# A change to a kernel

A Trainium2 kernel in raw Bass. Each change is traced through the code before it is run; then its result is given, and at the end why.

## The inputs

From the reference program:

~~~python
D_MODEL = 1024
BATCH = 1
SEQ = 256
DEPTH = 2
N_META = 16
A_HEADS = 8
A_HEAD_DIM = 64
KV_LATENT = 128
IDX_HEADS = 8
IDX_DIM = 64
TOPK_MAX = 256
Q_BLOCK = 128
R_HEADS = 4
R_QK_DIM = 64
R_V_DIM = 128
R_CHUNK = 128
ROPE_BASE = 10000.0
N_EXPERTS = 64
N_GROUPS = 8
TOP_GROUPS = 4
TOP_K = 8
D_EXPERT = 256
D_SHARED = 256
ROUTE_SCALE = 2.5
MOE_BLOCK = 128
DN_ALPHA = (2 * DEPTH) ** 0.25
DN_BETA = (8 * DEPTH) ** -0.25
EPS = 1e-6
IN_COLS = (A_HEADS * A_HEAD_DIM, KV_LATENT, IDX_HEADS * IDX_DIM, IDX_DIM, IDX_HEADS,
           R_HEADS * R_QK_DIM, R_HEADS * R_QK_DIM, R_HEADS * R_V_DIM, R_HEADS * R_V_DIM)
D_IN = sum(IN_COLS)
SPLIT_POINTS = tuple(int(v) for v in np.cumsum(IN_COLS)[:-1])
V_COL_START = SPLIT_POINTS[6]
V_COL_END = SPLIT_POINTS[7]
MIX_WIDTH = A_HEADS * A_HEAD_DIM + R_HEADS * R_V_DIM
kernel_name = "hymba_dsa_retnet_deepnorm_moe"
_drawn_inputs = setup_inputs
def setup_inputs(seed: int = 0) -> dict:
    key = jax.random.key(seed)
    ks = jax.random.split(key, 24)
    L = DEPTH
    def nrm(k, shape, scale):
        return jax.random.normal(k, shape, jnp.float32) * scale
    x = nrm(ks[0], (BATCH, SEQ, D_MODEL), 1.0)
    meta_tokens = nrm(ks[1], (N_META, D_MODEL), 1.0)
    w_in = nrm(ks[2], (L, D_MODEL, D_IN), D_MODEL ** -0.5)
    w_in = w_in.at[:, :, V_COL_START:V_COL_END].multiply(DN_BETA)
    w_uk = nrm(ks[3], (L, A_HEADS, A_HEAD_DIM, KV_LATENT), KV_LATENT ** -0.5)
    w_uv = nrm(ks[4], (L, A_HEADS, KV_LATENT, A_HEAD_DIM), KV_LATENT ** -0.5 * DN_BETA)
    kv_norm_w = 1.0 + nrm(ks[5], (L, KV_LATENT), 0.02)
    ret_norm_w = 1.0 + nrm(ks[6], (L, R_HEADS * R_V_DIM), 0.02)
    w_o = nrm(ks[7], (L, MIX_WIDTH, D_MODEL), MIX_WIDTH ** -0.5 * DN_BETA)
    ln1_g = 1.0 + nrm(ks[8], (L, D_MODEL), 0.02)
    ln1_b = nrm(ks[9], (L, D_MODEL), 0.02)
    w_router = nrm(ks[10], (L, D_MODEL, N_EXPERTS), D_MODEL ** -0.5)
    router_bias = nrm(ks[11], (L, N_EXPERTS), 0.01)
    w_gate = nrm(ks[12], (L, N_EXPERTS, D_MODEL, D_EXPERT), D_MODEL ** -0.5)
    w_up = nrm(ks[13], (L, N_EXPERTS, D_MODEL, D_EXPERT), D_MODEL ** -0.5)
    w_down = nrm(ks[14], (L, N_EXPERTS, D_EXPERT, D_MODEL), D_EXPERT ** -0.5 * DN_BETA)
    ws_gate = nrm(ks[15], (L, D_MODEL, D_SHARED), D_MODEL ** -0.5)
    ws_up = nrm(ks[16], (L, D_MODEL, D_SHARED), D_MODEL ** -0.5)
    ws_down = nrm(ks[17], (L, D_SHARED, D_MODEL), D_SHARED ** -0.5 * DN_BETA)
    ln2_g = 1.0 + nrm(ks[18], (L, D_MODEL), 0.02)
    ln2_b = nrm(ks[19], (L, D_MODEL), 0.02)
    return {"x": x, "meta_tokens": meta_tokens, "w_in": w_in, "w_uk": w_uk, "w_uv": w_uv,
            "kv_norm_w": kv_norm_w, "ret_norm_w": ret_norm_w, "w_o": w_o,
            "ln1_g": ln1_g, "ln1_b": ln1_b, "w_router": w_router, "router_bias": router_bias,
            "w_gate": w_gate, "w_up": w_up, "w_down": w_down,
            "ws_gate": ws_gate, "ws_up": ws_up, "ws_down": ws_down,
            "ln2_g": ln2_g, "ln2_b": ln2_b}
def setup_inputs(seed=0):
    import zlib
    import numpy as np
    out = dict(_drawn_inputs(seed))
    spreads = {}
    factors = {'kv_norm_w': 8.0, 'ret_norm_w': 3.068}
    for name, (base, spread) in spreads.items():
        noise = np.random.default_rng([zlib.crc32(name.encode()), seed]).standard_normal(out[name].shape)
        drawn = base * np.exp(spread * noise) if base else spread * noise
        out[name] = __import__('jax').numpy.asarray(drawn.astype(out[name].dtype))
    for name, factor in factors.items():
        out[name] = (out[name] * factor).astype(out[name].dtype)
    return out
~~~

## The kernel

This version passes the check below. Parts that the changes do not touch are left out, as marked.

~~~python
from contextlib import ExitStack
import numpy as np
import concourse.bass as bass
from concourse import mybir
F32 = mybir.dt.float32
I32 = mybir.dt.int32
ALU = mybir.AluOpType
ACT = mybir.ActivationFunctionType
AX = mybir.AxisListType.X
D = 1024
SEQ = 256
DEPTH = 2
META = 16
T = META + SEQ
# ... lines 15 to 17 left out
R_HEADS, R_QK, R_V = 4, 64, 128
E, GROUPS, TOP_GROUPS = 64, 8, 4
F = 256
EPS = 1e-6
ALPHA = (2 * DEPTH) ** 0.25
ROUTE_SCALE = 2.5
KC = D // 128
CHUNKS = [(0, 16), (16, 128), (144, 128)]
# ... lines 26 to 29 left out
PAIRS = E // 2
# ... lines 31 to 33 left out
XG = 4 * ROW
FAR = 4096.0
NEG = -1e30
TAKEN = -3e38
# ... lines 38 to 41 left out
QUERIES = [[0, 1, 2], [1, 2]]
FIRST = [0, META]
# ... lines 44 to 62 left out
FILL = [{2: ("qk2", 0, 4), 4: ("qk2", 4, 8), 6: ("qk0", 0, 8), 8: ("g1", 0, 4), 10: ("g1", 4, 8), 12: ("g2", 0, 4),
# ... lines 64 to 72 left out
NORMS = [(0, 0), (0, 1), (1, 0), (1, 1)]
NORM_ORDER = dict(TURN_ORDER)
NORM_ORDER[(1, 1)] = [1, 2]
NORM = dict(zip(NORMS, tally([NORM_ORDER[i] for i in NORMS])))
# ... lines 77 to 81 left out
OUT_BANKS = [(7,), (2, 3), (0, 1)]
SUM_BANKS = [(4,), (0, 1), (2, 3)]
EXTRA_SUMS = [EXTRA * len(row) for row in SUM_ORDER]
SCORED = [3, 5]
# ... lines 86 to 103 left out
def shape_constants():
# ... lines 105 to 109 left out
    for n, (t0, w) in enumerate(CHUNKS):
# ... lines 111 to 114 left out
    ahead = np.arange(T)[None, :] - p[:, None]
# ... lines 116 to 122 left out
    c["tri"] = np.tile((np.arange(8)[None, :] < np.arange(8)[:, None]).reshape(1, 64), (128, 1))
# ... lines 124 to 126 left out
def decoder_kernel(nc, a, out):
    ctx = ExitStack()
    with ctx:
        def sb(name, shape, dt=F32):
            return ctx.enter_context(nc.sbuf_tensor(name, shape, dt))
        def sem(name):
            return ctx.enter_context(nc.semaphore(name))
        def per_layer(name):
            return [sem(f"{name}_{l}") for l in range(DEPTH)]
        bank = [ctx.enter_context(nc.psum_tensor(f"bank{i}", [128, 512], F32)) for i in range(8)]
        ring = sb("ring", [128, 6, 4096])
        const = sb("const", [128, N_CONST])
        ROWS_AT, FEATURES_AT, REGION_AT, REGION = 0, 3 * D, 3 * D + KC * T, 15232
# ... lines 140 to 142 left out
        hT = arena[:, FEATURES_AT:REGION_AT].rearrange("p (k t) -> p k t", k=KC)
# ... lines 144 to 152 left out
        rbias = sb("rbias", [128, E])
# ... lines 154 to 170 left out
        best8 = sb("best8", [128, 8])
# ... lines 172 to 204 left out
        mo = carve([("xg", 2 * XG), ("xgT", 2 * 1024), ("slot7", 2048), ("selg", 2 * T), ("left", T),
                    ("gates", 192), ("logitT", T), ("score", 192),
                    ("biased", 192), ("best2", 192), ("grp", 24),
                    ("gt", 192), ("eq", 192), ("rank", 24), ("picked", 192), ("chosen", 192), ("tmp", 192),
                    ("gsum", 3), ("ginv", 3), ("cmax", 1), ("hid0", 256), ("quads", 256)])
# ... lines 210 to 228 left out
        gates = mo["gates"].rearrange("p (c e) -> p c e", c=3)
        rows3 = {n: mo[n].rearrange("p (c e) -> p c e", c=3)
                 for n in ("score", "biased", "best2", "grp", "rank", "picked", "chosen", "tmp")}
        cube = {n: mo[n].rearrange("p (c g e) -> p c g e", c=3, g=8) for n in ("best2", "gt", "eq", "biased")}
# ... lines 233 to 235 left out
        wsgu = region[:, 2 * XG:2 * XG + 4096].rearrange("p (k n) -> p k n", k=KC)
        rank_i = sb("rank_i", [128, 4 * PAIRS], I32)
# ... lines 238 to 256 left out
        small_moe = sem("small_moe")
# ... lines 258 to 316 left out
        h_ready_tok = sem("h_ready_tok")
# ... lines 318 to 325 left out
        router_copied = sem("router_copied")
        router_done = sem("router_done")
        score_ready = sem("score_ready")
# ... lines 329 to 334 stand in the diff
        quads_ready = per_layer("quads_ready")
        list_turned = per_layer("list_turned")
        ids_ready = per_layer("ids_ready")
        idf_ready = per_layer("idf_ready")
# ... lines 339 to 380 left out
        def meta_quads(b, cols, rows=META):
# ... lines 382 to 384 left out
        def _(sp):
            def load_in(l, s, k0=0, k1=KC, arrived=None):
                src = w_in_v[l:l + 1, :, k0:k1, IN_COLS[s][0]:IN_COLS[s][1]].rearrange("l p k n -> (l p) k n")
                sp.dma_start(in_slot(s)[:, k0:k1, :], src).then_inc(arrived or w_in_in[s], 16)
# ... lines 389 to 406 left out
            def load_next_in(l, rounds, skipped=False):
                for s in range(6):
                    used, per = ((gates_used[l - 1], 1), (gu_done[l - 1], 1), (y_done[l - 1], 2))[s % 3]
                    sp.wait_ge(used, per * (rounds * PAIRS + PAIRS - 1 + s // 3))
# ... lines 411 to 430 left out
            for l in range(DEPTH):
# ... lines 432 to 446 left out
                sp.dma_start(wsgu[:, :, 0:F], wsg_v[l:l + 1].rearrange("l p (k n) -> (l p) k n", k=KC)).then_inc(ws_gate_up_in, 16)
                sp.dma_start(wsgu[:, :, F:2 * F], wsu_v[l:l + 1].rearrange("l p (k n) -> (l p) k n", k=KC)).then_inc(ws_gate_up_in, 16)
# ... lines 449 to 454 left out
                sp.wait_ge(h_ready_tok, NORM[(l, 0)][2])
                load_part(l, 2, 2, 0)
                sp.wait_ge(gates_ready, l + 1)
                for n in QUERIES[l]:
                    t0, w = CHUNKS[n]
# ... lines 460 to 466 stand in the diff
                sp.wait_ge(h_stored, (48, 80)[l])
                sp.wait_ge(gathered[0][l], 64)
                load_part(l, 2, 2, 2)
                hold_here(sp, count_ready, l + 1)
                most = sp.value_load(count_i[0:1, 0:1], min_val=0, max_val=T)
                def load_pairs(r):
                    with sp.Fori(1, PAIRS // 3) as i:
                        for group in range(3):
                            for part in range(3):
                                load_part(l, i * 3 + group, group, part, r * PAIRS + i * 3 + group - 2)
                    for p in range(PAIRS - 2, PAIRS):
                        for part in range(3):
                            load_part(l, p, p % 3, part, r * PAIRS + p - 2)
                load_pairs(0)
                with sp.If(most > CAP):
                    with sp.Fori(1, ROUNDS) as r:
                        for p in range(3):
                            for part in range(3):
                                load_part(l, p, p, part, r * PAIRS)
# ... lines 486 to 496 left out
        def _(pe):
            ident = k["ident"]
            mm = pe.matmul
            def turn_h(event, n):
# ... lines 501 to 504 left out
                else:
                    pe.wait_ge(xhat_act, NORM[event][n])
# ... lines 507 to 509 left out
                for half, b in enumerate(TURN_BANKS[event][n]):
                    per = KC if n == 0 else 4
                    for j in range(per):
                        last = pe.transpose(bank[b][:, j * w:(j + 1) * w], rows[:, half * 4 + j, :], ident[0:w, 0:w])
                    last.then_inc(hT_turned, 1)
            def features_ready(event, n):
                if n:
                    pe.wait_ge(hT_act, FEATURE_ACT[event][n])
                pe.wait_ge(hT_dve, FEATURE_DVE[event][n])
# ... lines 519 to 529 stand in the diff
                    for q, o in enumerate(meta_quads(SUM_BANKS[0][0], 256)):
                        last = mm(o, selg[:, u, 0:META], y_sb[:, u, q * 256:(q + 1) * 256], start=False, stop=stop,
                                  skip_group_check=True)
                else:
                    t0, w = CHUNKS[n]
                    last = mm(bank[SUM_BANKS[n][half]][0:w, :], selg[:, u, t0:t0 + w], y_sb[:, u, half * 512:(half + 1) * 512],
                              start=False, stop=stop, skip_group_check=True)
                return last
            def round_(l, r, shared_piece=None):
                def pair(p, u, group, turn, opens=False):
# ... lines 540 to 545 left out
                    for part in range(2):
                        if part == 1:
                            pe.wait_ge(slot_in[base + 1], arrived)
                        w = slot(base + part).rearrange("p e (k f) -> p e k f", k=KC)
                        for kk in range(KC):
                            for e in range(2):
                                last = mm(bank[5][64 * e:64 * e + 64, part * F:(part + 1) * F],
                                          xgT[:, u, kk, 64 * e:64 * e + 64], w[:, e, kk, :],
                                          start=(kk == 0), stop=(kk == KC - 1))
                        last.then_inc((gates_used[l], gu_done[l])[part], 1)
# ... lines 556 to 601 left out
            for l in range(DEPTH):
                before = "start" if l == 0 else (l - 1, 1)
                lo = FIRST[l]
# ... lines 605 to 700 left out
                def logits(m):
# ... lines 702 to 710 left out
                    mm(bank[2 + m % 2][:, 0:KEYS[n]], q, ckvT[:, 0:KEYS[n]], start=True, stop=True).then_inc(logits_done, 1)
# ... lines 712 to 720 left out
                def out_latent(at, group, members):
                    n, cols = jobs[members[0]][0], 128 * len(members)
# ... lines 723 to 740 left out
                for m in range(len(jobs) + 4):
# ... lines 742 to 750 left out
                    if m in FILL[l]:
                        name, k0, k1 = FILL[l][m]
# ... lines 753 to 843 left out
                pe.wait_ge(small_moe, l * 32 + 32)
                wr3 = wr[:, :].rearrange("p (k e) -> p k e", k=KC)
                def router(t0, t1):
                    for kk in range(KC):
                        last = mm(bank[4][0:E, t0:t1], wr3[:, kk, :], hT[:, kk, t0:t1], start=(kk == 0), stop=(kk == KC - 1))
                    last.then_inc(router_sums, 1)
                def turn_scores(ns, part):
                    pe.wait_ge(router_copied, l * 2 + part + 1)
                    for n in ns:
# ... lines 853 to 863 stand in the diff
                                          wsgu[:, kk, q * 128:(q + 1) * 128], start=(kk == 0), stop=(kk == KC - 1))
                    if k1 == KC:
                        last.then_inc(shared_done, 1)
                def turn_hidden(n):
# ... lines 868 to 870 left out
                    for j in range(2):
                        last = pe.transpose(b[:, c0 + j * w:c0 + (j + 1) * w], hidden[n][0:w, j * 128:(j + 1) * 128], ident[0:w, 0:w])
                    last.then_inc(hid_turned, 1)
                if l == 0:
                    features_ready((l, 0), 0)
# ... lines 876 to 902 stand in the diff
                    t0, w = CHUNKS[n]
                    if n == 0:
                        for q, o in enumerate(meta_quads(SUM_BANKS[0][0], 256)):
                            last = mm(o, k["alpha"][0:w, 0:w], h_tok[0:w, 0, q * 256:(q + 1) * 256], start=True, stop=False,
                                      skip_group_check=True)
                    else:
                        for half, b in enumerate(SUM_BANKS[n]):
                            last = mm(bank[b][:, :], k["alpha"], h_tok[:, n, half * 512:(half + 1) * 512], start=True, stop=False,
                                      skip_group_check=True)
                    return last
                def shared_down(n, pieces):
                    t0, w = CHUNKS[n]
                    pe.wait_ge(shared_ready, SHARED[l][n])
                    for at in pieces:
# ... lines 917 to 921 left out
                        for o, c0, cols in parts:
                            last = mm(o, hsT[:, j, t0:t0 + w], wsd[:, j, c0:c0 + cols], start=False, stop=False,
                                      skip_group_check=True)
                    return last
                pe.wait_ge(h_ready_tok, NORM[(l, 0)][2])
# ... lines 927 to 930 left out
                pe.wait_ge(score_ready, SCORED[l])
# ... lines 932 to 943 left out
                pe.wait_ge(shared_ready, SHARED[l][QUERIES[l][0] if l == 0 else 2])
# ... lines 945 to 960 left out
        def _(act):
            def copy(o, i, s):
                act.activation(o, i, ACT.Copy).then_inc(s, 1)
            def rows_to_features(event, n):
# ... lines 965 to 967 left out
                if event == "start":
                    copy(hT[:, 0:4, t0:t0 + w], b[:, 0:4 * w].rearrange("p (k t) -> p k t", k=4), hT_act)
                    return
                l, ph = event
                for kk in range(4):
                    last = act.activation(hT[:, kk, t0:t0 + w], b[:, kk * w:(kk + 1) * w], ACT.Identity,
                                          scale=ln_gT[:, ph, l, kk:kk + 1], bias=ln_bT[:, ph, l, kk:kk + 1])
                last.then_inc(hT_act, 1)
            def normalise(l, ph, n):
                act.wait_ge(ln_shift_ready, NORM[(l, ph)][n])
# ... lines 978 to 982 left out
                elif ph == 0:
                    last = act.activation(xhat[ph][0:w, 0, :], h_tok[0:w, 0, :], ACT.Identity, scale=scale, bias=bias)
                else:
# ... lines 986 to 992 stand in the diff
                    if ph == 1:
                        normalise(l, ph, n)
# ... lines 995 to 1000 stand in the diff
                if order[-1]:
                    rows_to_features((l, ph), order[-1])
            def round_(l, r):
                def two_pairs(i, first=False, final=False):
                    for u in range(2):
# ... lines 1006 to 1009 left out
                        act.activation(mo["sg"], bank[5][:, 0:F], ACT.Sigmoid).then_inc(sig_ready[l], 1)
# ... lines 1011 to 1017 left out
                with act.Fori(1, PAIRS // 2 - 1) as i:
                    two_pairs(i)
                two_pairs(PAIRS // 2 - 1, final=True)
            rows_to_features("start", 1)
            rows_to_features("start", 2)
            for l in range(DEPTH):
                lo = FIRST[l]
# ... lines 1025 to 1049 left out
                if l:
                    act.wait_ge(h_ready_tok, NORM[(l - 1, 1)][0])
# ... lines 1052 to 1113 left out
                def gate_sigmoid(n):
                    w, cols = (CHUNKS[n][1], 4 * R_V) if n else (128, R_V)
# ... lines 1116 to 1118 left out
                    act.activation(sg_tmp[0:w, 0:cols], gate[0:w, n, 0:cols], ACT.Sigmoid).then_inc(gate_sig, 1)
                act.wait_ge(index_added, l * 16 + 16)
                gate_sigmoid(RET_ORDER[l][0])
                for b in range(4):
                    act.wait_ge(out_a_done, l * 4 + b + 1)
                    copy(mixT[b][:, lo:T], bank[OUT_A_BANK[b]][:, 0:T - lo], out_a_ready)
# ... lines 1125 to 1131 left out
                def router_rows(t0, t1, part):
                    act.wait_ge(router_sums, l * 2 + part + 1)
                    copy(mo["logitT"][0:E, t0:t1], bank[4][0:E, t0:t1], router_copied)
                def scores(ns, part):
                    act.wait_ge(router_done, l * 2 + part + 1)
                    act.wait_ge(moe_clear, l + 1)
# ... lines 1138 to 1145 stand in the diff
                act.activation(mo["xg"], const[:, 0:2 * XG], ACT.Copy, scale=0.0).then_inc(rows_clear, 1)
                def shared_gate(n):
                    act.wait_ge(h_ready_tok, NORM[(l, 0)][1])
                    act.wait_ge(shared_done, SHARED[l][n])
                    w = CHUNKS[n][1]
                    if n:
                        act.activation(hidden[n], bank[7 - n][:, 0:F], ACT.Sigmoid).then_inc(shared_sig, 1)
# ... lines 1153 to 1176 left out
        def _(dve):
            steps = [0]
            def step(ins):
                steps[0] += 1
                ins.then_inc(dve_step, 1)
            def after_steps():
                dve.wait_ge(dve_step, steps[0])
# ... lines 1184 to 1206 left out
            def part_stats(l, ph, n, half):
                w = CHUNKS[n][1]
                dve.wait_ge(mix_done if ph == 0 else sums_done, (MIXED if ph == 0 else SUMMED)[l][(n, half)])
                if n == 0:
                    quads = meta_quads((OUT_BANKS if ph == 0 else SUM_BANKS)[0][0], 256)
# ... lines 1212 to 1229 left out
            def close_stats(l, ph, n):
# ... lines 1231 to 1235 left out
                dve.tensor_scalar(ln_var[0:w, n:n + 1], ln_mv[0:w, n, 1:2], EPS, None, ALU.add).then_inc(ln_var_ready, 1)
# ... lines 1237 to 1240 left out
            def shift(l, ph, n):
                w = CHUNKS[n][1]
                dve.wait_ge(ln_rstd_ready, NORM[(l, ph)][n])
# ... lines 1244 to 1249 left out
            def finish(l, ph, n):
                w = CHUNKS[n][1]
                dve.wait_ge(ln_par_in, (2 * l + ph + 1) * 32)
                dve.wait_ge(xhat_act, NORM[(l, ph)][n])
# ... lines 1254 to 1257 left out
                dve.tensor_tensor(h_tok[0:w, n, :], h_tok[0:w, n, :], ln_par[0:w, 1, :], ALU.add).then_inc(h_ready_tok, 1)
# ... lines 1259 to 1290 left out
            def last_norm(l):
                def centre(n):
                    dve.wait_ge(ln_par_in, (2 * l + 2) * 32)
                    for half, b in enumerate(SUM_BANKS[n]):
                        cols = slice(half * 512, (half + 1) * 512)
                        step(dve.scalar_tensor_tensor(xhat[1][:, n, cols], bank[b][:, :], ln_mv[:, n, 0:1], ln_par[:, 0, cols],
                                                      ALU.subtract, ALU.mult))
                def scale(n):
                    dve.wait_ge(ln_rstd_ready, NORM[(l, 1)][n])
                    after_steps()
                    dve.scalar_tensor_tensor(h_tok[:, n, :], xhat[1][:, n, :], ln_rstd[:, n:n + 1], ln_par[:, 1, :],
                                             ALU.mult, ALU.add).then_inc(out_ready, 1)
# ... lines 1303 to 1308 left out
            def make_lists(l, r, j0=0, j1=CAP // 8):
                left = mo["left"][0:64, FIRST[l]:T]
                for j in range(j0, j1):
                    eight = mo["list"][0:64, 8 * j:8 * j + 8]
                    dve.max(eight, left).then_inc(list_step[l], 1)
# ... lines 1314 to 1322 stand in the diff
                    dve.match_replace(left, eight, left, 0.0).then_inc(list_step[l], 1)
                    dve.wait_ge(list_step[l], 2 * j + 2)
            def repeat_lists(l, r):
                dve.wait_ge(list_step[l], r * (CAP // 4) + CAP // 4)
                dve.tensor_copy(mo["quads"][0:64, :].rearrange("p (h q s) -> p h q s", h=2, q=4),
# ... lines 1328 to 1336 stand in the diff
                def turned(q, u, arrived, first=False):
                    dve.wait_ge(gathered[u][l], r * 1024 + arrived * 64)
                    if not first:
# ... lines 1340 to 1344 left out
                def read_gate(q, u):
                    dve.scalar_tensor_tensor(mo["gpair"].rearrange("p (b e) -> p b e", b=4),
                                             xg[:, u, :, bass.ds(QUARTER + q * 2, 2)], 1.0,
                                             k["half"].rearrange("p (b e) -> p b e", b=4), ALU.mult, ALU.mult,
# ... lines 1349 to 1363 left out
                def two_pairs(i, first=False, final=False):
                    for u in range(2):
# ... lines 1366 to 1372 left out
                        dve.tensor_scalar(selg[:, u, lo:T], k["iota_t"][:, lo:T], mo["idf"][:, bass.ds(p, 1)],
                                          mo["gsel"][:, u:u + 1], ALU.is_equal, ALU.mult).then_inc(selg_ready[l], 1)
                        dve.wait_ge(sig_ready[l], r * 32 + p + 1)
                        dve.tensor_tensor(mo["ha"], mo["sg"], bank[5][:, 0:F], ALU.mult).then_inc(ha_ready[l], 1)
# ... lines 1377 to 1380 left out
                        dve.tensor_tensor(mo["h"], mo["ha"], bank[5][:, F:2 * F], ALU.mult).then_inc(h_ready[l], 1)
                        dve.wait_ge(ht_done[l], r * 32 + p + 1)
                        dve.tensor_copy(mo["h2"], bank[7][:, 0:F]).then_inc(ht_ready[l], 1)
# ... lines 1384 to 1392 left out
            for l in range(DEPTH):
                lo = FIRST[l]
# ... lines 1395 to 1399 left out
                dve.tensor_scalar(wi[:, 1:3, :], bank[6][:, 72:216].rearrange("p (c n) -> p c n", c=2)[:, :, 64:72],
                                  I_HEADS ** -0.5, None, ALU.mult).then_inc(wi_ready, 1)
                def proj(name):
                    dve.wait_ge(proj_done, PROJ[l][name])
                    dve.tensor_copy(qiT[:, int(name[-1]), lo:T], bank[PROJ_BANK[name]][:, 0:T - lo]).then_inc(proj_dve, 1)
                dve.wait_ge(ckv_ssq, l * 3 + 3)
                dve.tensor_scalar(ckv_var[:, :], ssq[:, :], 1.0 / LAT, EPS, ALU.mult, ALU.add).then_inc(ckv_var_ready, 1)
# ... lines 1407 to 1409 left out
                for n, (t0, w) in enumerate(CHUNKS):
                    dve.scalar_tensor_tensor(ckv[0:w, n, :], bank[7][0:w, n * 128:(n + 1) * 128], ckv_rstd[0:w, n:n + 1],
                                             kvn_w[0:w, :], ALU.mult, ALU.mult).then_inc(ckv_ready, 1)
# ... lines 1413 to 1415 left out
                def choose(n, first):
                    K = KEYS[n]
                    wk = work[:, 0:K]
                    for h in range(I_HEADS):
# ... lines 1420 to 1422 left out
                        dve.scalar_tensor_tensor(wk, rl[:, m % 2, 0:K], wi[:, n, h:h + 1], causal[n] if h == 0 else wk,
                                                 ALU.mult, ALU.add).then_inc(index_added, 1)
# ... lines 1425 to 1440 left out
                for m in range(len(jobs) + 4):
# ... lines 1442 to 1453 left out
                    if 1 <= m <= len(jobs):
                        dve.wait_ge(exp_done, jb + m)
                        dve.reciprocal(row_inv[:, m - 1:m], row_sum[:, m - 1:m]).then_inc(inv_ready, 1)
# ... lines 1457 to 1478 left out
                def ret_norm(n):
                    b = bank[RET_BANK[n]]
                    dve.wait_ge(ret_out, RET[l][n])
                    for c, rows, cols in ret_parts(n):
                        step(dve.bn_stats(ret_stats[rows, c, :], b[rows, cols]))
                    after_steps()
                    for c, rows, cols in ret_parts(n):
                        step(dve.bn_aggr(ret_mv[rows, c, :], ret_stats[rows, c, :]))
                    after_steps()
                    dve.tensor_scalar(ret_var[:, 4 * n:4 * n + 4], ret_mv[:, 4 * n:4 * n + 4, 1], EPS, None, ALU.add)\
                        .then_inc(ret_var_ready, 1)
                def ret_gate(n):
                    dve.wait_ge(ret_rstd_ready, RET[l][n])
                    for c, rows, cols in ret_parts(n):
                        step(dve.tensor_scalar(o_ret[rows, n, cols], bank[RET_BANK[n]][rows, cols],
                                               ret_mv[rows, c, 0:1], ret_rstd[rows, c:c + 1], ALU.subtract, ALU.mult))
                    dve.wait_ge(gate_ready, RET[l][n])
                    after_steps()
                    o, g_ = (o_ret[:, n, :], gate[:, n, :]) if n else (o_ret[:, 0, 0:R_V], gate[:, 0, 0:R_V])
                    dve.tensor_tensor(o, o, g_, ALU.mult).then_inc(ret_ready, 1)
# ... lines 1499 to 1502 left out
                    ret_norm(0)
                ret_gate(2)
                if l == 0:
# ... lines 1506 to 1561 stand in the diff
                    if n:
                        parts = [(hidden[n], bank[7 - n][:, 0:F], bank[7 - n][:, F:2 * F])]
                    else:
                        parts = [(hidden[0][0:w, q * 128:(q + 1) * 128], bank[7][32 * q:32 * q + w, 256:384],
                                  bank[7][32 * (q + 2):32 * (q + 2) + w, 256:384]) for q in range(2)]
                    for o, g, _ in parts:
                        step(dve.tensor_tensor(o, o, g, ALU.mult))
                    after_steps()
                    for o, _, u in parts:
                        last = dve.tensor_tensor(o, o, u, ALU.mult)
                    last.then_inc(hid_ready, 1)
                dve.wait_ge(chosen_turned, l + 1)
# ... lines 1574 to 1581 stand in the diff
                hold_here(dve, count_ready, l + 1)
                most = dve.value_load(count_i[0:1, 0:1], min_val=0, max_val=T)
                round_(l, 0, False, shared_hidden)
                with dve.If(most > CAP):
# ... lines 1586 to 1593 left out
        def _(pool):
            steps = [0]
            def step(ins):
                steps[0] += 1
                ins.then_inc(pool_step, 1)
            def after_steps():
                pool.wait_ge(pool_step, steps[0])
            step(pool.memset(half_pow[:, :], -0.5))
            after_steps()
# ... lines 1603 to 1607 left out
            def load_moe(l):
                pool.dma_start(wr, a["w_router"][l:l + 1].rearrange("l (p k) e -> (l p) (k e)", k=KC)).then_inc(small_moe, 16)
                pool.dma_start(rbias[:, :], a["router_bias"][l:l + 1, :].partition_broadcast(128)).then_inc(small_moe, 16)
# ... lines 1611 to 1613 left out
            def rstd(l, ph, n):
                w = CHUNKS[n][1]
                pool.wait_ge(ln_var_ready, NORM[(l, ph)][n])
                pool.tensor_tensor(ln_rstd[0:w, n:n + 1], ln_var[0:w, n:n + 1], half_pow[0:w, 0:1], ALU.pow)\
                    .then_inc(ln_rstd_ready, 1)
            def finish(l, n):
                rows = slice(0, CHUNKS[n][1])
                pool.wait_ge(ln_par_in, (2 * l + 1) * 32)
                pool.wait_ge(xhat_act, NORM[(l, 0)][n])
# ... lines 1623 to 1626 left out
                pool.tensor_tensor(h_tok[rows, n, :], h_tok[rows, n, :], ln_par[rows, 1, :], ALU.add).then_inc(h_ready_tok, 1)
# ... lines 1628 to 1649 left out
            pool.dma_start(retn_w0[:, :], a["ret_norm_w"][0:1, :].rearrange("l (h v) -> (l h) v", h=R_HEADS)
                           .unsqueeze(1).to_broadcast([R_HEADS, 32, R_V])).then_inc(retn_w0_in, 16)
            for l in range(DEPTH):
# ... lines 1653 to 1656 left out
                for j, n in enumerate((1, 2, 0)):
# ... lines 1658 to 1669 left out
                    pool.tensor_tensor(x[:, :, 1, :], xa[:, :, 1, :], xb[:, :, 1, :], ALU.add).then_inc(rot_ready, 1)
# ... lines 1671 to 1674 left out
                for n in RET_ORDER[l]:
                    w, cols, weight = (CHUNKS[n][1], 4 * R_V, retn_w) if n else (128, R_V, retn_w0)
                    pool.wait_ge(gate_sig, RET[l][n])
                    pool.tensor_tensor(gate[0:w, n, 0:cols], gate[0:w, n, 0:cols], sg_tmp[0:w, 0:cols], ALU.mult).then_inc(gate_mul, 1)
                    pool.wait_ge(gate_mul, RET[l][n])
                    pool.tensor_tensor(gate[0:w, n, 0:cols], gate[0:w, n, 0:cols], weight[0:w, :], ALU.mult).then_inc(gate_ready, 1)
# ... lines 1681 to 1684 left out
                pool.memset(mo["score"], 0.5).then_inc(moe_clear, 1)
# ... lines 1686 to 1689 left out
                for n in QUERIES[l]:
                    t0, w = CHUNKS[n]
                    pool.wait_ge(h_ready_tok, NORM[(l, 0)][n])
# ... lines 1693 to 1704 left out
                if l + 1 < DEPTH:
                    pool.wait_ge(gates_used[l], PAIRS - 2)
# ... lines 1707 to 1710 left out
                if l + 1 < DEPTH:
                    pool.wait_ge(h_ready_tok, NORM[(l, 1)][0])
# ... lines 1713 to 1732 left out
~~~

## The check

Each version is built for the chip and then run in the instruction-level simulator with its race detector on. The run must end, and the outputs must be finite and agree with the reference within bounds. A version can fail by a data race, a semaphore race, a deadlock, NaN or inf, wrong values, a read of memory that it has not written, or a refusal by the build. The simulator fills memory that was never written with NaN and refuses most reads of bytes that still belong to an earlier tile.

## Change 1, to the kernel above

~~~diff
--- before.py
+++ after.py
@@ -329,6 +329,7 @@
         chosen_ready = sem("chosen_ready")
         gates_ready = sem("gates_ready")
         chosen_turned = sem("chosen_turned")
+        chosen_counted = sem("chosen_counted")
         left_ready = sem("left_ready")
         sums_open = sem("sums_open")
         list_step = per_layer("list_step")
@@ -460,7 +461,7 @@
                     sp.dma_start(h_quads[t0:t0 + w, :, QUARTER:ROW], gates[0:w, n, :].unsqueeze(1).to_broadcast([w, 4, E]))\
                         .then_inc(gates_stored, 16)
                 sp.wait_ge(shared_done, SHARED[l][0 if l == 0 else 2])
-                sp.wait_ge(chosen_turned, l + 1)
+                sp.wait_ge(chosen_counted, l + 1)
                 sp.wait_ge(gates_stored, (48, 80)[l])
                 load_part(l, 2, 2, 1)
                 sp.wait_ge(sums_open, l + 1)
@@ -519,11 +520,12 @@
             def turn_lists(l, r):
                 hold_here(pe, quads_ready[l], r + 1)
                 own = ident[0:64, 0:64].rearrange("p (q e) -> p e q", e=2)
+                for b in range(4):
+                    last = mm(bank[7][:, PAIRS * b:PAIRS * (b + 1)], mo["quads"][0:64, 128 * (b % 2):128 * (b % 2) + 128],
+                              own[:, b // 2, :], start=True, stop=True)
+                last.then_inc(list_turned[l], 1)
                 for e in range(2):
-                    mm(bank[7][64 * e:64 * e + 64, 0:PAIRS], mo["list"][0:64, :], own[:, e, :], start=True, stop=True)
-                for b in range(4):
-                    last = mm(bank[7][:, PAIRS * (b + 1):PAIRS * (b + 2)], mo["quads"][0:64, 128 * (b % 2):128 * (b % 2) + 128],
-                              own[:, b // 2, :], start=True, stop=True)
+                    last = mm(bank[6][64 * e:64 * e + 64, 0:PAIRS], mo["list"][0:64, :], own[:, e, :], start=True, stop=True)
                 last.then_inc(list_turned[l], 1)
             def scatter(l, u, n, half, stop=False):
                 if n == 0:
@@ -853,11 +855,11 @@
                         t0, w = CHUNKS[n]
                         last = pe.transpose(bank[7][0:w, n * E:(n + 1) * E], mo["logitT"][0:E, t0:t0 + w], ident[0:E, 0:E])
                     last.then_inc(router_done, 1)
-                def shared(n, k0=0, k1=KC):
+                def shared(n, k0=0, k1=KC, cols=slice(0, 2 * F)):
                     t0, w = CHUNKS[n]
                     for kk in range(k0, k1):
                         if n:
-                            last = mm(bank[7 - n][0:w, :], hT[:, kk, t0:t0 + w], wsgu[:, kk, :], start=(kk == 0), stop=(kk == KC - 1))
+                            last = mm(bank[7 - n][0:w, cols], hT[:, kk, t0:t0 + w], wsgu[:, kk, cols], start=(kk == 0), stop=(kk == KC - 1))
                         else:
                             for q in range(4):
                                 last = mm(bank[7][32 * q:32 * q + META, 256:384], hT[:, kk, 0:META],
@@ -876,27 +878,30 @@
                 features_ready((l, 0), 1)
                 router(lo, 144)
                 pe.wait_ge(ws_gate_up_in, l * 32 + 32)
-                shared(1, 0, 2)
+                shared(1, 0, 1)
+                turn_scores(QUERIES[l][:-1], 0)
                 turn_h((l, 0), 2)
-                turn_scores(QUERIES[l][:-1], 0)
-                shared(1, 2, 4)
+                shared(1, 1, 2)
                 features_ready((l, 0), 2)
                 router(144, T)
-                shared(1, 4, 5)
+                shared(1, 2, 3, slice(0, F))
                 turn_scores([2], 1)
-                shared(1, 5, KC)
-                shared(2, 0, 5)
+                shared(1, 2, 3, slice(F, 2 * F))
+                shared(1, 3, KC)
+                shared(2, 0, 3)
                 pe.wait_ge(const_in, 16)
-                pe.wait_ge(chosen_ready, l + 1)
+                pe.wait_ge(chosen_ready, l * 2 + 2)
                 ch = rows3["chosen"]
                 for n in QUERIES[l]:
                     t0, w = CHUNKS[n]
-                    pe.transpose(bank[4][0:64, t0:t0 + w], ch[0:w, n, :], ident[0:w, 0:w])
+                    last = pe.transpose(bank[4][0:64, t0:t0 + w], ch[0:w, n, :], ident[0:w, 0:w])
+                last.then_inc(chosen_turned, 1)
+                shared(2, 3, 6)
                 for n in QUERIES[l]:
                     last = mm(bank[4][:, 448:512], k["ones"][0:CHUNKS[n][1], :], ch[0:CHUNKS[n][1], n, :],
                               start=(n == QUERIES[l][0]), stop=(n == 2))
-                last.then_inc(chosen_turned, 1)
-                shared(2, 5, KC)
+                last.then_inc(chosen_counted, 1)
+                shared(2, 6, KC)
                 if l == 0:
                     shared(0)
                 def open_sums(n):
@@ -986,7 +991,7 @@
                     for q, o in enumerate(meta_quads(SUM_BANKS[0][0], 256)):
                         last = act.activation(xhat[ph][0:w, 0, q * 256:(q + 1) * 256], o, ACT.Identity, scale=scale, bias=bias)
                 last.then_inc(xhat_act, 1)
-            def layer_norm(l, ph, between=None):
+            def layer_norm(l, ph, ahead=None, between=None):
                 act.wait_ge(ln_cols_in, 64)
                 order = NORM_ORDER[(l, ph)]
                 for j, n in enumerate(order):
@@ -995,6 +1000,8 @@
                     if j and order[j - 1]:
                         rows_to_features((l, ph), order[j - 1])
                     if ph == 0:
+                        if n == order[-1]:
+                            ahead()
                         normalise(l, ph, n)
                 if between:
                     between()
@@ -1138,8 +1145,7 @@
                     for n in ns:
                         w = CHUNKS[n][1]
                         act.activation(rows3["score"][0:w, n, :], bank[7][0:w, n * E:(n + 1) * E], ACT.Sigmoid).then_inc(score_ready, 1)
-                layer_norm(l, 0, lambda: router_rows(lo, 144, 0))
-                scores(QUERIES[l][:-1], 0)
+                layer_norm(l, 0, lambda: router_rows(lo, 144, 0), lambda: scores(QUERIES[l][:-1], 0))
                 router_rows(144, T, 1)
                 scores([2], 1)
                 act.wait_ge(const_in, 16)
@@ -1314,9 +1320,11 @@
                     hold_here(dve, list_step[l], r * (CAP // 4) + 2 * j + 1)
                     dve.match_replace(left, eight, left, 0.0).then_inc(list_step[l], 1)
                     hold_here(dve, list_step[l], r * (CAP // 4) + 2 * j + 2)
-            def first_lists(l):
+            def first_lists(l, between):
                 left = mo["left"][0:64, FIRST[l]:T]
                 for j in range(CAP // 8):
+                    if j == 1:
+                        between()
                     eight = mo["list"][0:64, 8 * j:8 * j + 8]
                     dve.max(eight, left).then_inc(list_step[l], 1)
                     dve.wait_ge(list_step[l], 2 * j + 1)
@@ -1328,9 +1336,10 @@
                                 mo["list"][0:64, :].rearrange("p (h s) -> p h s", h=2).unsqueeze(2).to_broadcast([64, 2, 4, 32]))\
                     .then_inc(quads_ready[l], 1)
             def read_lists(l, r):
-                dve.wait_ge(list_turned[l], r + 1)
-                dve.tensor_scalar(rank_i[:, :], bank[7][:, PAIRS:5 * PAIRS], -4.0, k["quarter"], ALU.mult, ALU.add).then_inc(ids_ready[l], 1)
-                dve.tensor_scalar(mo["idf"], bank[7][:, 0:PAIRS], -1.0, None, ALU.mult).then_inc(idf_ready[l], 1)
+                dve.wait_ge(list_turned[l], r * 2 + 1)
+                dve.tensor_scalar(rank_i[:, :], bank[7][:, 0:4 * PAIRS], -4.0, k["quarter"], ALU.mult, ALU.add).then_inc(ids_ready[l], 1)
+                dve.wait_ge(list_turned[l], r * 2 + 2)
+                dve.tensor_scalar(mo["idf"], bank[6][:, 0:PAIRS], -1.0, None, ALU.mult).then_inc(idf_ready[l], 1)
                 dve.wait_ge(idf_ready[l], r + 1)
             def round_(l, r, extra, shared_hidden=None):
                 lo = FIRST[l]
@@ -1506,56 +1515,64 @@
                     ret_gate(0)
                 mixer_norm(l)
                 s3 = rows3
+                def choose_experts(ns):
+                    nq, own_chunks = len(ns), slice(ns[0], ns[-1] + 1)
+                    part = {n: s3[n][:, own_chunks, :] for n in s3}
+                    cubes = {n: cube[n][:, own_chunks, :, :] for n in cube}
+                    step(dve.tensor_tensor(part["biased"], part["score"], rbias[:, :].unsqueeze(1).to_broadcast([128, nq, E]), ALU.add))
+                    after_steps()
+                    for n in ns:
+                        for gr in range(GROUPS):
+                            step(dve.max(cube["best2"][:, n, gr, :], cube["biased"][:, n, gr, :]))
+                    after_steps()
+                    step(dve.tensor_tensor(part["grp"], cubes["best2"][:, :, :, 0], cubes["best2"][:, :, :, 1], ALU.add))
+                    after_steps()
+                    other = part["grp"].unsqueeze(2).to_broadcast([128, nq, 8, 8])
+                    own = part["grp"].unsqueeze(3).to_broadcast([128, nq, 8, 8])
+                    step(dve.tensor_tensor(cubes["gt"], other, own, ALU.is_gt))
+                    step(dve.tensor_tensor(cubes["eq"], other, own, ALU.is_equal))
+                    after_steps()
+                    gt = mo["gt"].rearrange("p (c n) -> p c n", c=3)[:, own_chunks, :]
+                    eq = mo["eq"].rearrange("p (c n) -> p c n", c=3)[:, own_chunks, :]
+                    step(dve.tensor_tensor(eq, eq, k["tri"].unsqueeze(1).to_broadcast([128, nq, 64]), ALU.mult))
+                    after_steps()
+                    step(dve.tensor_tensor(gt, gt, eq, ALU.add))
+                    after_steps()
+                    step(dve.tensor_reduce(part["rank"], cubes["gt"], AX, ALU.add))
+                    after_steps()
+                    step(dve.tensor_scalar(part["rank"], part["rank"], TOP_GROUPS - 0.5, NEG, ALU.is_gt, ALU.mult))
+                    after_steps()
+                    step(dve.tensor_tensor(cubes["biased"], cubes["biased"], part["rank"].unsqueeze(3).to_broadcast([128, nq, 8, 8]),
+                                           ALU.add))
+                    after_steps()
+                    for n in ns:
+                        step(dve.max(best8[:, :], s3["biased"][:, n, :]))
+                        after_steps()
+                        step(dve.match_replace(s3["picked"][:, n, :], best8[:, :], s3["biased"][:, n, :], TAKEN))
+                        after_steps()
+                    dve.tensor_scalar(part["chosen"], part["picked"], -2e38, None, ALU.is_le).then_inc(chosen_ready, 1)
+                dve.wait_ge(small_moe, l * 32 + 32)
+                dve.wait_ge(h_ready_tok, NORM[(l, 0)][1])
+                dve.wait_ge(score_ready, SCORED[l] - 1)
+                choose_experts(QUERIES[l][:-1])
+                dve.wait_ge(h_ready_tok, NORM[(l, 0)][2])
+                dve.wait_ge(score_ready, SCORED[l])
+                choose_experts([2])
                 own_chunks = slice(QUERIES[l][0], 3)
                 nq = len(QUERIES[l])
                 part = {n: s3[n][:, own_chunks, :] for n in s3}
-                cubes = {n: cube[n][:, own_chunks, :, :] for n in cube}
-                dve.wait_ge(h_ready_tok, NORM[(l, 0)][2])
-                dve.wait_ge(score_ready, SCORED[l])
-                dve.wait_ge(small_moe, l * 32 + 32)
-                step(dve.tensor_tensor(part["biased"], part["score"], rbias[:, :].unsqueeze(1).to_broadcast([128, nq, E]), ALU.add))
-                after_steps()
-                for n in QUERIES[l]:
-                    for gr in range(GROUPS):
-                        step(dve.max(cube["best2"][:, n, gr, :], cube["biased"][:, n, gr, :]))
-                after_steps()
-                step(dve.tensor_tensor(part["grp"], cubes["best2"][:, :, :, 0], cubes["best2"][:, :, :, 1], ALU.add))
-                after_steps()
-                other = part["grp"].unsqueeze(2).to_broadcast([128, nq, 8, 8])
-                own = part["grp"].unsqueeze(3).to_broadcast([128, nq, 8, 8])
-                step(dve.tensor_tensor(cubes["gt"], other, own, ALU.is_gt))
-                step(dve.tensor_tensor(cubes["eq"], other, own, ALU.is_equal))
-                after_steps()
-                gt = mo["gt"].rearrange("p (c n) -> p c n", c=3)[:, own_chunks, :]
-                eq = mo["eq"].rearrange("p (c n) -> p c n", c=3)[:, own_chunks, :]
-                step(dve.tensor_tensor(eq, eq, k["tri"].unsqueeze(1).to_broadcast([128, nq, 64]), ALU.mult))
-                after_steps()
-                step(dve.tensor_tensor(gt, gt, eq, ALU.add))
-                after_steps()
-                step(dve.tensor_reduce(part["rank"], cubes["gt"], AX, ALU.add))
-                after_steps()
-                step(dve.tensor_scalar(part["rank"], part["rank"], TOP_GROUPS - 0.5, NEG, ALU.is_gt, ALU.mult))
-                after_steps()
-                step(dve.tensor_tensor(cubes["biased"], cubes["biased"], part["rank"].unsqueeze(3).to_broadcast([128, nq, 8, 8]),
-                                       ALU.add))
-                after_steps()
-                for n in QUERIES[l]:
-                    step(dve.max(best8[:, :], s3["biased"][:, n, :]))
-                    after_steps()
-                    step(dve.match_replace(s3["picked"][:, n, :], best8[:, :], s3["biased"][:, n, :], TAKEN))
-                    after_steps()
-                dve.tensor_scalar(part["chosen"], part["picked"], -2e38, None, ALU.is_le).then_inc(chosen_ready, 1)
-                dve.wait_ge(chosen_ready, l + 1)
+                gsum, ginv = mo["gsum"][:, own_chunks], mo["ginv"][:, own_chunks]
+                dve.wait_ge(chosen_ready, l * 2 + 2)
                 step(dve.tensor_tensor(part["tmp"], part["score"], part["chosen"], ALU.mult))
                 after_steps()
-                gsum, ginv = mo["gsum"][:, own_chunks], mo["ginv"][:, own_chunks]
                 step(dve.tensor_reduce(gsum, part["tmp"], AX, ALU.add))
-                after_steps()
-                step(dve.reciprocal(ginv, gsum))
-                after_steps()
-                dve.scalar_tensor_tensor(gates[:, own_chunks, :], part["tmp"], ROUTE_SCALE,
-                                         ginv.unsqueeze(2).to_broadcast([128, nq, E]), ALU.mult, ALU.mult)\
-                    .then_inc(gates_ready, 1)
+                def close_gates():
+                    after_steps()
+                    step(dve.reciprocal(ginv, gsum))
+                    after_steps()
+                    dve.scalar_tensor_tensor(gates[:, own_chunks, :], part["tmp"], ROUTE_SCALE,
+                                             ginv.unsqueeze(2).to_broadcast([128, nq, E]), ALU.mult, ALU.mult)\
+                        .then_inc(gates_ready, 1)
                 def shared_hidden(n):
                     dve.wait_ge(shared_sig, SHARED[l][n])
                     w = CHUNKS[n][1]
@@ -1574,8 +1591,9 @@
                 dve.scalar_tensor_tensor(mo["left"][0:64, lo:T], bank[4][0:64, lo:T], -1.0, k["iota_t"][0:64, lo:T],
                                          ALU.mult, ALU.mult).then_inc(left_ready, 1)
                 dve.wait_ge(left_ready, l + 1)
-                first_lists(l)
+                first_lists(l, close_gates)
                 repeat_lists(l, 0)
+                dve.wait_ge(chosen_counted, l + 1)
                 step(dve.tensor_reduce(mo["cmax"][0:1, :], bank[4][0:1, 448:512], AX, ALU.max))
                 after_steps()
                 dve.tensor_copy(count_i[0:1, :], mo["cmax"][0:1, :]).then_inc(count_ready, 1)
~~~

### Trace

1. The hunks in order.
 - New semaphore `chosen_counted`. SP waits on it instead of `chosen_turned`.
 - `turn_lists`: the quads go to bank 7 columns 0:128 and are signalled. The list goes to bank 6 columns 0:32 and is signalled again.
 - `shared` gains `cols`. The PE order of `shared(1)`, `turn_scores`, `turn_h` and `shared(2)` changes.
 - The `chosen` transposes signal `chosen_turned`. `shared(2, 3, 6)` follows, then the ones matmuls in bank 4 columns 448:512 signal `chosen_counted`.
 - ACT `layer_norm` gains `ahead`; `scores` of part 0 becomes `between`.
 - `first_lists` gains `between`. `read_lists` waits for 2r+1 and 2r+2.
 - DVE `choose_experts` runs twice per layer. `close_gates` is deferred. A wait on `chosen_counted` precedes `cmax`.

2. ACT and PE cycle? At n = 2 ACT runs `rows_to_features` for the previous chunk, if that chunk is not 0, then `ahead()`, which waits `router_sums >= 2l+1`. PE gives that from `router(lo, 144)`, which needs features of chunk 1 (and chunk 0 in layer 0, from DVE). ACT then sends `router_copied`, and normalises chunk 2. PE does `shared(1, 0, 1)`, then `turn_scores` on `router_copied >= 2l+1`, then `turn_h` on `xhat_act`. Each is sent without needing the later one. `scores` waits `router_done >= 2l+1`, sent before `turn_h(…, 2)`, and then `moe_clear`. The waits before that Pool memset are left out; nothing printed ties them to chunk 2's features. No cycle is printed.

3. Part 1 of the scores: `turn_scores([2], 1)` writes bank 7 columns 128:192 after `router_copied >= 2l+2`. ACT sends this after `scores` part 0 in its FIFO queue, so bank 7 is not being read by those sigmoids.

4. Accumulation of `shared(1)` in bank 6: kk = 0 is full width with `start=True`; kk = 1 is full; kk = 2 is columns 0:256 and later 256:512, both with `start=False`; kk = 3 to 7 are full. Every column gets 8 terms. The bits were set over all 512 columns by kk = 0, and no other start in bank 6 intervenes. `shared(2)` covers 0..2, 3..5, 6..7 in bank 5. `shared_done` still rises once per chunk, where `k1 == KC`.

5. Expert choice: layer 0 takes [0, 1] then [2]; layer 1 takes [1] then [2]. `own_chunks` is 0:2 or 1:2, then 2:3, with `nq` 2 or 1, then 1. Shapes agree. `SCORED` is [3, 5], so the first wait is for 2 and then 4, matching two and one sigmoids. `small_moe` is waited for before `rbias` is read. `chosen_ready` ends at 2 and 4, and PE waits `l * 2 + 2`. `best8` is reused between calls, but each `match_replace` is followed by `after_steps`. This closes.

6. `close_gates` runs at j = 1, before the second `dve.max`. It starts with `after_steps()`, covering the `gsum` reduce. `gates_ready` is sent once a layer, and needs only DVE and `chosen_turned`. PE sends `chosen_turned` after `chosen_ready`, so the SP wait for `gates_ready` can end.

7. Bank 4: DVE waits `chosen_turned` and reads `bank[4][0:64, lo:T]`. PE meanwhile goes on through `shared(2, 3, 6)` to
 `last = mm(bank[4][:, 448:512], k["ones"]...`
 Are these ordered? No wait lies between. The addresses differ (columns below 272 against 448:512), yet both use bank 4 and quadrants 0 and 1. The Trainium skill's PSUM page says a TensorE write and a VectorE read in one bank and quadrant collide at the same time, disjoint columns included. Three 512-column matmuls separate them, while DVE has two small operations and this 272-column read. That distance makes overlap unlikely, but it is not an order. `cmax` itself is closed by `dve.wait_ge(chosen_counted, l + 1)`.

8. Counts in `turn_lists`: two increments per round, so 1 and 2 in round 0, 3 and 4 in round 1. `read_lists` waits r*2+1 and r*2+2, which match. Bank 7 columns 0:128 stay clear of 256:384, where `shared(0)` left chunk 0's products. DVE reads bank 7 for `rank_i` while PE writes bank 6, so that pair does not collide.

9. What does bank 6 hold when the list goes there? `shared(1)` writes `bank[7 - n]`, bank 6, with the gate product in columns 0:256 and the up product in 256:512. ACT reads the gate for its sigmoid. DVE reads both in `shared_hidden(1)`:
 `parts = [(hidden[n], bank[7 - n][:, 0:F], bank[7 - n][:, F:2 * F])]`
 The new write is `bank[6][64 * e:64 * e + 64, 0:PAIRS]`: all 128 partitions, columns 0:32, inside the gate product of chunk 1.

10. When does DVE run `shared_hidden(1)`? After its definition the printed DVE code is: wait `chosen_turned`, `left`, `first_lists(l, close_gates)`, `repeat_lists(l, 0)`, the count, `hold_here`, `value_load`, then `round_(l, 0, False, shared_hidden)`. No call appears before `round_`; it is handed over as an argument. `repeat_lists` has already sent `quads_ready`, and `turn_lists` waits for just that: `hold_here(pe, quads_ready[l], r + 1)`. So PE may write bank 6 while DVE still has the gate product to multiply.

11. Could PE be held elsewhere? Only a `hid_ready` wait before `turn_lists` would do it, for instance a `turn_hidden(1)` first. The call sites on PE (lines 932 to 943) and in DVE's `round_` (1349 to 1363) are left out. If `round_` begins with `read_lists`, DVE waits `list_turned` first, so PE must write bank 6 before `shared_hidden(1)`; columns 0:32 of the gate are then certainly lost. If it begins with `shared_hidden(1)`, the write is unordered unless PE also waits for `hid_ready` first. ACT's sigmoid read of bank 6 also has no printed order with the new write. The old form used bank 7 columns 0:160, which held no shared product.

12. Weighing. The first and strongest fault is the list matmul in bank 6 against DVE's reads of chunk 1's gate product, in layer 0 round 0. The bank 4 overlap of step 7 is a weaker one of the same kind. An ordered overwrite would instead give wrong values, but with ACT's or DVE's reads unordered the race detector should speak first. Only hidden waits on `hid_ready` could save bank 6. The forecast is a data race.

Verdict before the run: it fails with a data race (chance of passing: 20 in 100).

### Result

The version failed with a data race.

~~~text
PsumBankConflict: PSUM bank conflict (core 0): DVE READ(bank4) and the earlier PE WRITE(bank4) both use PSUM bank 4, partitions 0-31, and nothing orders them: the earlier instruction is PE instruction #536 and engine DVE is only synchronized with PE instructions through #530.
Prior Instruction I-1269 :  PE Matmult out=[dt.float32@bank4_set+448:[[512, 128], [1, 64]]] in=[dt.float32@arena_set+14512:[[22528, 128], [1, 64]], dt.float32@const_set+128:[[3161, 128], [1, 128]]] start_tensor_calc=False stop_tensor_calc=True tile_size=(128, 128) tile_position=(0, 0)  update:S[chosen_counted]++1
Current Instruction I-7244 : DVE TensorScalarPtr wait:S[chosen_turned]>=1 out=[dt.float32@arena_set+12448:[[22528, 64], [1, 272]]] in=[dt.float32@bank4_set:[[512, 64], [1, 272]], -1, dt.float32@const_set+2816:[[3161, 64], [1, 272]]] op0=AluOpType.mult reverse0=False op1=AluOpType.mult reverse1=False apply_transpose=False is_tensor_scalar_addr=False is_scalar_tensor_tensor=True is_tensor_tensor_scan=False negate_second_output=False  update:S[left_ready]++1
~~~

## Trying a fix

Step 7 found it: PE #536, the ones matmul at bank4+448, and DVE I-7244, which waits only `chosen_turned`, share bank 4. PE must wait for `left_ready`. Steps 10 and 11 show the likely second slip, bank 6; an `ids_ready` hold permits bank 7 instead.

~~~diff
--- before.py
+++ after.py
@@ -525,6 +525,7 @@
                               own[:, b // 2, :], start=True, stop=True)
                 last.then_inc(list_turned[l], 1)
+                hold_here(pe, ids_ready[l], r + 1)
                 for e in range(2):
-                    last = mm(bank[6][64 * e:64 * e + 64, 0:PAIRS], mo["list"][0:64, :], own[:, e, :], start=True, stop=True)
+                    last = mm(bank[7][64 * e:64 * e + 64, 4 * PAIRS:5 * PAIRS], mo["list"][0:64, :], own[:, e, :], start=True, stop=True)
                 last.then_inc(list_turned[l], 1)
             def scatter(l, u, n, half, stop=False):
@@ -898,4 +899,5 @@
                 last.then_inc(chosen_turned, 1)
                 shared(2, 3, 6)
+                pe.wait_ge(left_ready, l + 1)
                 for n in QUERIES[l]:
                     last = mm(bank[4][:, 448:512], k["ones"][0:CHUNKS[n][1], :], ch[0:CHUNKS[n][1], n, :],
@@ -1340,5 +1342,5 @@
                 dve.tensor_scalar(rank_i[:, :], bank[7][:, 0:4 * PAIRS], -4.0, k["quarter"], ALU.mult, ALU.add).then_inc(ids_ready[l], 1)
                 dve.wait_ge(list_turned[l], r * 2 + 2)
-                dve.tensor_scalar(mo["idf"], bank[6][:, 0:PAIRS], -1.0, None, ALU.mult).then_inc(idf_ready[l], 1)
+                dve.tensor_scalar(mo["idf"], bank[7][:, 4 * PAIRS:5 * PAIRS], -1.0, None, ALU.mult).then_inc(idf_ready[l], 1)
                 dve.wait_ge(idf_ready[l], r + 1)
             def round_(l, r, extra, shared_hidden=None):
~~~

`left_ready` rises once per layer and needs only `chosen_turned`, so PE writes columns 448:512 after the DVE read and no cycle forms. The list returns to the old 160-column span of bank 7, after DVE has read the quads; `ids_ready` rises once per round before DVE waits for the second `list_turned`. Risks are waits in left-out lines around `hold_here`, and layer 1, which the first run had not reached. A pass is likelier than not. Chance of passing: 77 in 100.

The patched version passed the check.

The run confirms that both edits together pass in the simulator, layer 1 included; the patched version was not run on a chip. The `left_ready` wait cures the bank 4 fault. The bank 7 move rests on left-out call sites and was not tested alone, so the need for it is unproven; it gives up the list matmuls' overlap with DVE's `rank_i` read. A DVE wait for `chosen_counted` before `left` would also order bank 4, later.

## Why change 1 failed

The deciding rule, in the message and on the Trainium skill's PSUM page, is same bank and same quadrant, whatever the columns. Before the change `chosen_turned` sat on the last ones matmul, so DVE's one wait for it covered the transposes and the ones matmuls alike.

A chip is exposed too: an overlap in time raises `PSUM_COLLISION` and can corrupt the read. Whether this schedule overlaps on hardware is not run.

The trace in hindsight. The forecast was right, but by a wrong leading cause: step 12 made bank 6 "The first and strongest fault" and bank 4 "a weaker one". The run stopped at bank 4, which step 7 had found.

Step 7's "makes overlap unlikely" is an unproved timing guess. Step 11's "Only a `hid_ready` wait" and step 12's "Only hidden waits on `hid_ready`" are too strong.

Steps 10 to 12 rested on left-out call sites. The bank 6 doubt stays open: no run reached that write, and the patched version returns the list to bank 7 and so lacks it.

To carry over. When a completion signal moves earlier past some matmuls, check every consumer of the old signal on another engine against those matmuls: their PSUM output by bank and quadrant, not by column, and the SBUF operands they read by bytes. The number of instructions in between is no order.
